# A change to a kernel

A Trainium2 kernel in raw Bass. Each change is traced through the code before it is run; then its result is given, and at the end why.

## The inputs

From the reference program:

~~~python
D_MODEL = 2048
BATCH = 1
SEQ = 256
DEPTH = 2
CHUNK = 64
Q_BLOCK = 128
N_A = DEPTH // 2
N_B = DEPTH - N_A
CONV_E = D_MODEL
CONV_WIDTH = 31
DIFF_HEADS = 8
DIFF_HEAD_DIM = 128
DIFF_QK = DIFF_HEADS * 2 * DIFF_HEAD_DIM
DIFF_V = DIFF_HEADS * 2 * DIFF_HEAD_DIM
EPS = 1e-6
DEPTH_2 = 1
SB_HEADS = 8
SB_HEAD_DIM = 128
SB_WIDTH = SB_HEADS * SB_HEAD_DIM
MLA_HEADS = 8
MLA_NOPE_DIM = 128
MLA_ROPE_DIM = 64
MLA_QK_DIM = MLA_NOPE_DIM + MLA_ROPE_DIM
MLA_V_DIM = 128
MLA_WIDTH = MLA_HEADS * MLA_V_DIM
Q_LORA_RANK = 512
KV_LORA_RANK = 256
ROPE_THETA = 10000.0
D_MIX = SB_WIDTH + MLA_WIDTH
IN_SPLITS = (SB_WIDTH, SB_WIDTH, SB_WIDTH, SB_WIDTH,
             Q_LORA_RANK, KV_LORA_RANK, MLA_ROPE_DIM, MLA_WIDTH)
D_IN = sum(IN_SPLITS)
_drawn_inputs = setup_inputs
def setup_inputs(seed=0):
    out = dict(first_inputs(seed))
    for name, value in second_inputs(seed + 1).items():
        if name != "x":
            out[name + "_2"] = value
    return out
def setup_inputs(seed=0):
    import zlib
    import numpy as np
    out = dict(_drawn_inputs(seed))
    spreads = {}
    factors = {'a_norm_g': 3.519,
     'a_ln_g': 4.238,
     'a_ln_b': 4.827,
     'kv_norm_g': 4.303,
     'k_norm_g': 5.376,
     'b_norm_g': 4.44,
     'b_q_norm_g': 5.962,
     'b_lambda': 4.225,
     'b_subln_g': 21.717,
     'q_norm_w_2': 30.462,
     'kv_norm_w_2': 19.667,
     'pre_norm_w_2': 2.962,
     'post_norm_w_2': 49.4}
    for name, (base, spread) in spreads.items():
        noise = np.random.default_rng([zlib.crc32(name.encode()), seed]).standard_normal(out[name].shape)
        drawn = base * np.exp(spread * noise) if base else spread * noise
        out[name] = __import__('jax').numpy.asarray(drawn.astype(out[name].dtype))
    for name, factor in factors.items():
        out[name] = (out[name] * factor).astype(out[name].dtype)
    return out
~~~

## The kernel

This version passes the check below. Parts that the changes do not touch are left out, as marked.

~~~python
import math
import numpy as np
import concourse.bass as bass
from concourse import mybir
from contextlib import ExitStack
F32 = mybir.dt.float32
F32R = mybir.dt.float32r
ACT = mybir.ActivationFunctionType
ALU = mybir.AluOpType
AX = mybir.AxisListType
P = 128
SEQ = 256
TT = SEQ // P
D = 2048
KT = D // P
NC = 512
# ... lines 17 to 19 left out
DH = 128
ROT = 64
HEADS = 8
# ... lines 23 to 26 left out
CHUNKS = []
# ... lines 28 to 40 left out
for part in ("sb_q", "sb_k", "sb_v", "mla_gate", "sb_gate"):
    CHUNKS += [("w_in_2", IN2[part] + j * NC, NC, UP, "B", 0) for j in range(2)]
CHUNKS += [("w_out_2", j * NC, NC, UP[8:] + UP[:8], "A", 0) for j in range(4)]
C_Z, C_OUT, C_K, C_V, C_Q, C_ZB, C_OUTB = 8, 12, 16, 20, 24, 28, 32
C_CQ, C_CKV, C_QR, C_QN, C_KN, C_VN, C_SBQ, C_SBK, C_SBV, C_MG, C_SG, C_OUT2 = 36, 37, 38, 39, 41, 43, 45, 47, 49, 51, 53, 55
TURNED = set(range(C_QN, C_VN))
BY_HEADS = {C_QR: (DH + ROT, ROT)}
BY_HEADS.update({c: (DH + ROT, DH) for c in range(C_QN, C_KN)})
# ... lines 49 to 55 stand in the diff
        order[2 * i:2 * i + 2] = [2 * n, 2 * n + 1]
# ... lines 57 to 67 stand in the diff
                       + [(g["c"] + c, i) for i in range(at, to) for c in range(2)]
# ... lines 69 to 71 left out
DONE = [max(u for u, (c, _) in enumerate(UNITS) if c == n) + 1 for n in range(NCH)]
# ... lines 73 to 84 stand in the diff
RAW_SLOT = [u % (RAW_WIDE if WIDE_FROM <= u < WIDE_TO else RAW) for u in range(NU)]
LOADS = [2 if c in BY_HEADS else 1 for c, _ in UNITS]
# ... lines 87 to 161 left out
MLA_FROM, MLA_STEP = FIRST[C_SBQ] + 3, 5
# ... lines 163 to 169 left out
EVENTS = [(f"x{j}", "direct") for j in range(8)] + [(f"y{j}", "copy") for j in range(4)]
# ... lines 171 to 187 left out
LO_NO = {n: i for i, n in enumerate([n for n, k in EVENTS if k != "copy"])}
MUL_NO = {n: i for i, n in enumerate([n for n, k in EVENTS if k == "mul"])}
COPY_NO = {n: i for i, n in enumerate([n for n, k in EVENTS if k == "copy"])}
RS = [("x", 2), ("ln", 2), ("x1", 2)] + [(f"k{j}", 8) for j in range(4)] + [(f"q{j}", 8) for j in range(3)]
# ... lines 192 to 198 stand in the diff
                ("b_subln_g", 2), ("q_norm_w_2", 4), ("kv_norm_w_2", 2)):
    ROWS[name] = (sum(k for _, k in ROWS.values()), n)
# ... lines 201 to 212 left out
moments_full moments_ready normed silu_ready x1_ready x1_kept x1_scale_ready x2_ready x2_scale_ready
# ... lines 214 to 219 stand in the diff
s_scores s_soft s_keep s_log s_keep_hi s_keep_lo s_later s_logit s_weight s_masked s_out s_out_copied
d_v_hi d_v_lo d_pt_lo
y_scaled y_squared final_ready tok0_done post_partial post_guess last_scaled last_diag last_full last_ready last_stored""".split()
def hybrid_program(nc, t, out):
    with ExitStack() as ctx:
        def sb(name, shape, dt=F32):
            return ctx.enter_context(nc.sbuf_tensor(name, shape, dt))
        S = {n: ctx.enter_context(nc.semaphore(n)) for n in SEMS}
        with nc.sbuf_tensor("x_res_r", [P, TT, D], F32R) as x_res_r:
            pass
        x_res = sb("x_res", [P, TT, D])
        with nc.sbuf_tensor("tap_products", [P, SUMS + ADDENDS, 4, SEQ], F32) as tap_products:
            pass
        hi = {"B": sb("actB_hi", [P, KT, SEQ], F32R)}
        lo = {"B": sb("actB_lo", [P, KT, SEQ], F32R)}
        with nc.sbuf_tensor("room_a", [P, KT * SEQ], F32) as room_a:
            pass
        hi["A"] = sb("actA_hi", [P, KT, SEQ], F32R)
        lo["A"] = sb("actA_lo", [P, KT, SEQ], F32R)
        with nc.sbuf_tensor("w_raw", [P, RAW_WIDE, 2 * NC], F32) as w_raw:
            pass
        sb("w_raw_room", [P, RAW, 2 * NC])
        with nc.sbuf_tensor("heads_out_r", [P, 4, TT, 2 * DH], F32R) as heads_out_r:
# ... lines 243 to 246 left out
        with nc.sbuf_tensor("stage_r", [P, 2, TT, NC], F32R) as stage_r:
            pass
        stage = sb("stage", [P, 2, TT, NC])
        with nc.sbuf_tensor("work_r", [P, 2, 384], F32R) as work_r:
            pass
        work = sb("work", [P, 2, 384])
        with nc.sbuf_tensor("probs_r", [P, 384], F32R) as probs_r:
            pass
        probs_t = sb("probs_t", [P, 384])
# ... lines 256 to 258 left out
        after = sb("after", [P, P], F32R)
# ... lines 260 to 269 left out
        with nc.sbuf_tensor("aux_r", [P, 14592], F32R) as aux_r:
            pass
        aux = sb("aux", [P, 14592])
        PS = ctx.enter_context(nc.psum_tensor("PS", [P, 8, NC], F32))
# ... lines 274 to 292 left out
        H8 = HEADS * SEQ
        qn_t, kn_t, qr_t = view(0, HEADS, SEQ), view(H8, HEADS, SEQ), view(2 * H8, HEADS, SEQ)
        v_mla, sq_t, sk_t = view(3 * H8, TT, HEADS * DH), view(4 * H8, HEADS, SEQ), view(5 * H8, HEADS, SEQ)
        v_sb, kr_t = view(6 * H8, TT, HEADS * DH), view(7 * H8, SEQ)
# ... lines 297 to 301 left out
        junk = heads_out[:, :, :, :].rearrange("p a b c -> p (a b c)")
# ... lines 303 to 317 left out
        neg_max, sums, recips, neg_r = small(4), small(4), small(4), small(2)
# ... lines 319 to 334 left out
        def gain(name, i):
            r, _ = ROWS[name]
            return gains[:, r + i:r + i + 1]
# ... lines 338 to 344 stand in the diff
            w = CHUNKS[UNITS[u][0]][2]
            if u in KEPT:
                m = KEPT.index(u)
                return (hi["B"].rearrange("p k s -> p (k s)")[:, 2 * w * m:2 * w * (m + 1)],
                        lo["B"].rearrange("p k s -> p (k s)")[:, 2 * w * m:2 * w * (m + 1)])
            n = PART_SLOT[u]
            if n < PARTS:
                return w_hi[:, n, 0:2 * w], w_lo[:, n, 0:2 * w]
            return tuple(w_more[:, 2 * (n - PARTS) + i, :] for i in range(2))
        def bank_pair(i):
            return PS[:, 4 + i, :].rearrange("p (c s) -> p c s", c=2)
        def seven_acts(n):
            return aux[:, KT * SEQ:KT * SEQ + 512 * n].rearrange("p (k t n) -> p k t n", k=2 * n, t=TT)
        def seven_acts_hi(n):
# ... lines 359 to 365 stand in the diff
                room = hi["A"].rearrange("p k s -> p (k s)") if all_r else room_a
# ... lines 367 to 369 left out
        def sum_pair(n, half):
            return sum_room(n, half, False)
# ... lines 372 to 377 stand in the diff
        def joined(c, tok):
# ... lines 379 to 396 left out
        def chunk_done(eng, c):
            eng.wait_ge(S["units_done"], DONE[c])
        def transposed(eng, name):
            eng.wait_ge(S["t_full"], T_NO[name] + 1)
# ... lines 401 to 496 left out
        def _(act):
            n_chain = [0]
            def link(ins):
                n_chain[0] += 1
                ins.then_inc(S["act_chain"], 1)
                act.wait_ge(S["act_chain"], n_chain[0])
# ... lines 503 to 566 left out
            def squares_of_output(c, j):
                for tok in range(TT):
# ... lines 569 to 574 left out
                    if c == NCH - 1:
# ... lines 576 to 580 left out
                        nc.scalar.activation(r["y"], r["ln"], ACT.Exp, scale=-0.5).then_inc(S["post_guess"], 1)
            def evacuate(c, dst, func, scale, w=None, last=True):
                if func in (ACT.Silu, ACT.Sigmoid):
                    want(SILU if func == ACT.Silu else SIGMOID)
                chunk_done(act, c)
                for tok in range(TT):
                    ins = nc.scalar.activation(dst(tok), chunk_bank(c, tok, w), func,
                                               scale=1.0 if scale is None else scale[:, tok:tok + 1])
# ... lines 589 to 598 stand in the diff
            def z_stage(j):
                return stage_at(j) if j < 2 else lambda tok: z_late[:, 2 * (j - 2) + tok, :]
            r_x, r_x1, r_x2 = root["x"]["r"], root["x1"]["r"], root["x2"]["r"]
            want(EXP_LN)
            def x_parts(j):
                hi_parts(f"x{j}", "A", 2 * j, "a_norm_g", tiles=range(2), src=lambda i: x_t[:, 2 * j + i, :])
            split(0)
            split(1)
            x_parts(1)
# ... lines 608 to 623 stand in the diff
                        nc.scalar.activation(qn_t[:, h, :], PS[:, 6, 0:SEQ], ACT.Copy)\
# ... lines 625 to 633 left out
                for g in SEVEN:
# ... lines 635 to 640 stand in the diff
                    n = SEVEN_AT[u + 2]
                    for half in range(2):
# ... lines 643 to 648 stand in the diff
                        nc.scalar.activation(seven_acts_hi(m), seven_sums(aux, m), ACT.Copy)\
                            .then_inc(S["sevens_acts_hi"], 1)
                for n, g in enumerate(SEVEN):
                    if u == DONE[g["c"] + 1] + 1 and g["c"] < C_Q:
                        act.wait_ge(S["sevens_joined"], joins(g["c"] + 1))
                        for tok in range(TT):
                            at = (g["c"] - C_V) * NC
# ... lines 656 to 877 left out
                if s == 0 and c - 1 in TURNED:
# ... lines 879 to 881 left out
                    for i in range(2):
                        at = 4 * (j % 2) + 2 * i
                        ins = nc.scalar.activation(dst[:, at:at + 2, :],
                                                   chunk_bank(c - 1, i).rearrange("p (h n) -> p h n", h=2), ACT.Copy,
                                                   scale=scale)
                    ins.then_inc(S["chunk_read_act"], 1)
# ... lines 888 to 904 stand in the diff
                        act.wait_ge(S["s_scores"], h + 1)
# ... lines 906 to 965 left out
        def _(dve):
# ... lines 967 to 969 left out
            def note(ins):
                n_chain[0] += 1
                ins.then_inc(S["dve_chain"], 1)
                return n_chain[0]
            def link(ins):
                dve.wait_ge(S["dve_chain"], note(ins))
            def split(u):
# ... lines 977 to 979 left out
                if u < HALVED:
# ... lines 981 to 984 left out
                        lo_parts("A", 0, gain_of("a_norm_g", 0), tiles=(1,), src=lambda i: x_t[:, i, :])
                    dve.wait_ge(S["w_hi_ready"], u + 1)
                    V.tensor_tensor(w_lo[:, u, w:2 * w], w_raw[:, u, w:2 * w], w_hi[:, u, w:2 * w].bitcast(F32),
                                    ALU.subtract).then_inc(S["w_lo_ready"], 1)
# ... lines 989 to 992 left out
                V.tensor_tensor(wl, w_raw[:, RAW_SLOT[u], f:2 * w], wh.bitcast(F32), ALU.subtract)\
# ... lines 994 to 999 stand in the diff
                if n >= 2:
                    dve.wait_ge(S["units_done"], [v for v in SEVEN_AT][n - 2] + 2)
# ... lines 1002 to 1004 left out
                V.tensor_tensor(t1_t3, w_raw[:, at + 1, :].rearrange("p (m n) -> p m n", m=2),
                                w_raw[:, at:at + 2, 0:NC], ALU.subtract).then_inc(S["sums_made"], 1)
# ... lines 1007 to 1043 left out
            def finish_sevens(c):
                chunk_done(dve, c)
                dve.wait_ge(S["dve_chain"], n_chain[0])
                first = c == SEVEN[IN_SEVEN[c]]["c"]
                for tok in range(TT):
# ... lines 1049 to 1054 stand in the diff
                dve.wait_ge(S["t_hi_ready"], n_hi[0])
            def lo_parts(which, k0, g, tiles=range(4), done="lo_ready", src=None):
                src = src or (lambda i: bank_pair(i // 2)[:, i % 2, :])
# ... lines 1058 to 1129 left out
                lo_parts("A", 2 * j, gain_of("a_norm_g", 2 * j), tiles=range(2), src=lambda i: x_t[:, 2 * j + i, :])
            dve.wait_ge(S["columns_loaded"], 16)
            dve.wait_ge(S["x0_loaded"], 16)
            V.tensor_scalar(hi["A"][:, 0, :], x_t[:, 0, :], gain("a_norm_g", 0), None, ALU.mult)\
                .then_inc(S["x_first_hi"], 1)
            dve.wait_ge(S["x_first_hi"], 1)
            V.scalar_tensor_tensor(lo["A"][:, 0, :], x_t[:, 0, :], gain("a_norm_g", 0),
                                   hi["A"][:, 0, :].bitcast(F32), ALU.mult, ALU.subtract).then_inc(S["x_first_lo"], 1)
# ... lines 1138 to 1219 left out
            for u, (c, s) in enumerate(UNITS):
                h, b = divmod(u - DIFF_FROM, DIFF_STEP)
                if 0 <= h < HEADS:
# ... lines 1223 to 1242 left out
                    if b == 4:
                        dve.wait_ge(S["d_out"], h + 1)
                        V.tensor_copy(heads_out[:, h % 4, :, :],
                                      PS[:, 7, :].rearrange("p (t n) -> p t n", t=TT))\
                            .then_inc(S["on_ready"], 1)
                    if b == 3:
                        dve.wait_ge(S["d_pt_copied"], h + 1)
                        V.tensor_tensor(d_probs_lo, PS[:, 6, 0:384], probs_r[:, :].bitcast(F32), ALU.subtract)\
# ... lines 1251 to 1261 stand in the diff
                        link(V.reciprocal(recips[:, 0:2], sums[:, 0:2]))
# ... lines 1263 to 1280 left out
                for n, g in enumerate(SEVEN):
                    if u == g["units"][-1] + 2:
# ... lines 1283 to 1290 stand in the diff
                    if u == DONE[g["c"]]:
# ... lines 1292 to 1355 left out
                        ins = V.tensor_tensor(lo["B"][:, at, :], conv[:, at, :], hi["B"][:, at, :].bitcast(F32),
                                              ALU.subtract)
# ... lines 1358 to 1421 left out
                    link(V.tensor_tensor(ckv_scale, root["ckv"]["r"], r_x2, ALU.mult))
# ... lines 1423 to 1428 left out
                    lo_parts("A", 4, gain_of("kv_norm_w_2", 0), tiles=range(2))
# ... lines 1430 to 1481 left out
        def _(pe):
            T = nc.tensor
            def t_free(name):
# ... lines 1485 to 1488 left out
                if kind == "copy":
                    pe.wait_ge(S["t_copied"], COPY_NO[prev] + 1)
                elif kind == "mul":
                    pe.wait_ge(S["t_multiplied"], 2 * MUL_NO[prev] + 2)
                else:
# ... lines 1494 to 1505 stand in the diff
                for f, e, q0 in pieces:
# ... lines 1507 to 1511 left out
            def staged(buf):
                return lambda tok, i: stage_r[:, buf, tok, i * P:(i + 1) * P]
# ... lines 1514 to 1537 left out
            def products(u, toks=range(TT)):
# ... lines 1539 to 1545 stand in the diff
                        pe.wait_ge(S[name], n)
                    else:
                        pe.wait_ge(S["chunk_read_act" if c - 2 not in B_CHUNKS else "y_ready"],
                                   acts_up_to(c - 2) if c - 2 not in B_CHUNKS else (c - 1) // 2)
                pe.wait_ge(S["lo_ready"], LO_NO[source[c, kts[2 * i + 1]]] + 1)
                first, last = i == 0, i == len(kts) // 2 - 1
                opens_last = False
                if c in IN_SEVEN:
                    g = SEVEN[IN_SEVEN[c]]
                    opens_last = c == g["c"] + 1 and i == min(n for n in range(8) if n not in g["quads"])
# ... lines 1556 to 1566 stand in the diff
                        ins = T.matmul(bank, al, wh[:, kk, :], start=False, stop=last and kk == 1)
                if TT - 1 in toks:
                    ins.then_inc(S["units_done"], 1)
                elif u == NU - 1:
# ... lines 1571 to 1577 stand in the diff
                opens, closes = q == 0, q == len(g["quads"]) - 1
                def act_parts(kk, tok):
# ... lines 1580 to 1585 stand in the diff
                    return [part[:, kk * NC:(kk + 1) * NC] for part in split_slot(u)]
                def weight_sums(half, m):
                    return [part[:, m * NC:(m + 1) * NC] for part in (sum_pair_hi(n, half), sum_pair_lo(n, half))]
                def one(bank, a, b, start, stop=False):
                    T.matmul(PS[:, bank, :], a[0], b[0], start=start, stop=False)
                    T.matmul(PS[:, bank, :], a[0], b[1], start=False, stop=False)
                    return T.matmul(PS[:, bank, :], a[1], b[0], start=False, stop=stop)
                def third():
# ... lines 1594 to 1621 stand in the diff
                    ins.then_inc(S["units_done"], 1)
            def turned_products(u):
                c, i = UNITS[u]
                _, _, w, kts, which, k_first = CHUNKS[c]
                pe.wait_ge(S["chunk_read_act"], acts_up_to(c - 2))
                pe.wait_ge(S["lo_ready"], LO_NO[source[c, kts[2 * i + 1]]] + 1)
# ... lines 1628 to 1674 left out
            for u, (c, s) in enumerate(UNITS):
# ... lines 1676 to 1760 left out
                for j in range(2):
                    if u == QU_AT[j]:
                        pe.wait_ge(S["qu_roped"], 1)
                        t_free(f"qu{j}")
                        for pair in range(2):
                            for tok in range(TT):
# ... lines 1767 to 1781 stand in the diff
                    if b == 0:
                        if h:
                            pe.wait_ge(S["m_out_copied"], h)
                        else:
                            pe.wait_ge(S["t_copied"], COPY_NO["qu1"] + 1)
                            pe.wait_ge(S["chunk_read_act"], acts_up_to(C_VN + 1))
                        scores(6, [(qn_t[:, h, :], kn_t[:, h, :]), (qr_t[:, h, :], kr_t[:, :])])\
                            .then_inc(S["m_scores"], 1)
# ... lines 1790 to 1796 stand in the diff
                        T.matmul(PS[:, 6, 0:SEQ], v_mla[:, 0, h * DH:(h + 1) * DH], probs_t[:, 0:SEQ],
# ... lines 1798 to 1801 left out
                if 0 <= h < HEADS:
                    if b == 0:
                        if h:
                            pe.wait_ge(S["s_log"], h)
                        else:
                            pe.wait_ge(S["m_out_copied"], HEADS)
# ... lines 1808 to 1810 left out
                    if b == 2:
# ... lines 1812 to 1817 stand in the diff
                        T.matmul(PS[:, 7, 0:384], after[:, :], keep_lo, start=False, stop=False)
                        T.matmul(PS[:, 7, P:SEQ], neg_ones[:, :], keep_lo[:, SEQ:384], start=False, stop=True)\
                            .then_inc(S["s_later"], 1)
# ... lines 1821 to 1827 stand in the diff
                    T.matmul(PS[:, 7, P:SEQ], v_sb[:, 1, h * DH:(h + 1) * DH], w[:, SEQ:384],
# ... lines 1829 to 1849 left out
def acts_up_to(c):
    return sum(1 for n in range(c + 1) if n not in BY_DVE and n not in B_CHUNKS)
# ... lines 1852 to 1862 left out
    for tok in range(TT):
        dve.wait_ge(S["y_squared"], 2 * j + tok + 1)
        ins = nc.vector.tensor_tensor(yw[:, tok, j * NC:(j + 1) * NC], chunk_bank(c, tok),
                                      post_gain[:, j * NC:(j + 1) * NC], ALU.mult)
# ... lines 1867 to 1898 left out
~~~

## The check

Each version is built for the chip and then run in the instruction-level simulator with its race detector on. The run must end, and the outputs must be finite and agree with the reference within bounds. A version can fail by a data race, a semaphore race, a deadlock, NaN or inf, wrong values, a read of memory that it has not written, or a refusal by the build. The simulator fills memory that was never written with NaN and refuses most reads of bytes that still belong to an earlier tile.

## Change 1, to the kernel above

~~~diff
--- before.py
+++ after.py
@@ -49,7 +49,15 @@
 BY_HEADS.update({c: (2 * DH, DH) for c in range(C_KN, C_SBQ)})
 NCH = len(CHUNKS)
 SEVEN = [dict(c=C_V + 2, which="A", quads=(0, 2, 4, 6), kept=0), dict(c=C_Q, which="B", quads=(3, 5), kept=1)]
-for g in SEVEN:
+LATE = [dict(c=C_SBQ, which="B", quads=(2, 4, 6), col1=(2, 3), col2=(0, 1), more=(4, 5, 7), turned="qu1"),
+        dict(c=C_SBK, which="B", quads=(3, 5), col1=(4, 5), col2=(2, 3), more=(7, 0, 1), turned="sq1"),
+        dict(c=C_SBV, which="B", quads=(3, 5), col1=(0, 1), col2=(4, 5), more=(7, 2, 3), turned="sk1")]
+LATE_BANKS = {}
+for g in LATE:
+    LATE_BANKS[g["c"]], LATE_BANKS[g["c"] + 1] = g["col1"], g["col2"]
+LATE_SUMS = max(len(g["quads"]) for g in LATE)
+LATE_PLAIN = 2 * min(len(g["quads"]) for g in LATE)
+for g in SEVEN + LATE:
     plain = [i for i in range(KT // 2) if i not in g["quads"]]
     order = [0] * KT
     for n, i in enumerate([*g["quads"], *plain]):
@@ -57,11 +65,12 @@
     for c in (g["c"], g["c"] + 1):
         CHUNKS[c] = CHUNKS[c][:3] + (order,) + CHUNKS[c][4:]
 IN_SEVEN = {c: n for n, g in enumerate(SEVEN) for c in (g["c"], g["c"] + 1)}
+IN_LATE = {c: n for n, g in enumerate(LATE) for c in (g["c"], g["c"] + 1)}
 UNITS = [(c, i) for c in range(NCH) for i in range(len(CHUNKS[c][3]) // 2)]
 for first in (C_OUT, C_OUTB):
     n = UNITS.index((first, 0))
     UNITS[n:n + 16] = [(first + c, 2 * g + i) for g in range(4) for c in range(2) for i in range(2)]
-for g in SEVEN:
+for g in SEVEN + LATE:
     n = UNITS.index((g["c"], 0))
     at, to = g["quads"][0], g["quads"][-1] + 1
     UNITS[n:n + 16] = ([(g["c"] + c, i) for c in range(2) for i in range(at)]
@@ -73,12 +82,14 @@
 JUST_DONE = {u: c for c, u in enumerate(DONE)}
 FIRST = [next(u for u, (c, _) in enumerate(UNITS) if c == n) for n in range(NCH)] + [len(UNITS)]
 NU = len(UNITS)
-for g in SEVEN:
+for g in SEVEN + LATE:
     g["units"] = [UNITS.index((g["c"], i)) for i in g["quads"]]
-SEVEN_AT = {u: n for n, u in enumerate(u for g in SEVEN for u in g["units"])}
-BY_PARTS = [n for n, g in enumerate(SEVEN) for _ in g["quads"]]
+SEVEN_AT = {u: n for n, u in enumerate(u for g in SEVEN + LATE for u in g["units"])}
+BY_PARTS = [n for n, g in enumerate(SEVEN + LATE) for _ in g["quads"]]
+LATE_FROM = sum(len(g["quads"]) for g in SEVEN)
 KEEP_PAIRS = [max(len(g["quads"]) for g in SEVEN if g["kept"] == n) for n in range(2)]
 KEEP_AT = [FIRST[C_V + 2] - 8, FIRST[C_Q] - 1]
+LATE_ACTS_AT, LATE_DIFF_AT = DONE[C_CQ - 1] + 3, DONE[C_CQ - 1] + 9
 HALF_SPLIT = {u + 1 for u in SEVEN_AT}
 RAW, RAW_WIDE, PARTS = 4, 6, 3
 WIDE_FROM, WIDE_TO = 0, 100
@@ -192,7 +203,7 @@
 RS += [("o0", 2), ("q3", 8)] + [(f"o{h}", 2) for h in range(1, HEADS)] + [("x2", 2), ("cq", 2), ("ckv", 2)]
 RS_NO = {n: i for i, (n, _) in enumerate(RS)}
 SS_NO = {n: i for i, n in enumerate([n for n, _ in RS if n not in ("x", "ln")])}
-BY_DVE = set(range(C_OUT, C_V)) | set(range(C_Q, C_ZB)) | set(range(C_OUTB, C_CQ)) | set(range(C_OUT2, NCH))
+BY_DVE = set(range(C_SBQ, C_MG)) | set(range(C_OUT, C_V)) | set(range(C_Q, C_ZB)) | set(range(C_OUTB, C_CQ)) | set(range(C_OUT2, NCH))
 ROWS = {}
 for name, n in (("a_norm_g", 16), ("a_ln_g", 16), ("a_ln_b", 16), ("a_dw_b", 16), ("kv_norm_g", 16),
                 ("b_norm_g", 16), ("pre_norm_w_2", 16), ("k_norm_g", 1), ("b_q_norm_g", 1),
@@ -214,6 +225,7 @@
 lam_in lam_exp angle_ready sines_ready
 on_ready
 sevens_whole sevens_acts sevens_acts_hi sevens_acts_lo sums_made sums_hi sums_lo sevens_first sevens_joined sevens_scaled
+late_acts late_acts_hi late_acts_lo late_diff late_diff_hi late_diff_lo late_first late_joined late_done
 d_scores d_negmax d_exp d_probs d_pt d_pt_copied d_out d_gated
 cq_scaled ckv_scaled kr_staged kr_roped qu_roped
 m_scores m_negmax m_exp m_probs m_pt m_pt_copied m_out m_out_copied
@@ -338,7 +350,8 @@
         def act_hi(which, k):
             return hi[which][:, k, :]
         def chunk_bank(c, tok, w=None):
-            return PS[:, 2 * (c % 2) + tok, 0:(w or CHUNKS[c][2])]
+            bank = LATE_BANKS[c][tok] if c in LATE_BANKS else 2 * (c % 2) + tok
+            return PS[:, bank, 0:(w or CHUNKS[c][2])]
         def w_view(ring, slot, w):
             return ring[:, slot, 0:2 * w].rearrange("p (k n) -> p k n", k=2)
         def split_slot(u):
@@ -359,7 +372,34 @@
             return aux_r[:, KT * SEQ:KT * SEQ + 512 * n].rearrange("p (m q n) -> p m q n", m=4, q=n)
         def seven_sums(room, n):
             return room[:, KT * SEQ + 2048:KT * SEQ + 2048 + 512 * n].rearrange("p (m q n) -> p m q n", m=4, q=n)
+        def flat_a(part):
+            return part["A"].rearrange("p k s -> p (k s)")
+        def late_sums(part):
+            return flat_a(part)[:, 2 * NC * 2:2 * NC * 2 + 512 * LATE_SUMS]\
+                .rearrange("p (m q n) -> p m q n", m=4, q=LATE_SUMS)
+        def late_diffs(lo_part):
+            more = (lo if lo_part else hi)
+            at, n = 4 * NC + 512 * LATE_SUMS, KT - LATE_PLAIN - 8
+            return [aux_r[:, 6 * H8 + lo_part * 8 * P:6 * H8 + (lo_part + 1) * 8 * P],
+                    flat_a(more)[:, at:at + n * P]]
+        def late_diff(lo_part, k):
+            d = k - LATE_PLAIN
+            return late_diffs(lo_part)[d // 8][:, d % 8 * P:(d % 8 + 1) * P]
+        def late_join(g, half, tok):
+            if g["c"] == C_SBV:
+                return junk[:, (2 * half + tok) * NC:(2 * half + tok + 1) * NC]
+            return stage[:, half, tok, :]
+        def late_out(g, half, tok):
+            if g["c"] == C_SBV:
+                return v_sb[:, tok, half * NC:(half + 1) * NC]
+            return stage[:, half, tok, :]
         def sum_room(n, half, all_r):
+            if n >= LATE_FROM:
+                if n % 2 == 0:
+                    return (flat_a(hi) if all_r else room_a)[:, half * 2 * NC:(half + 1) * 2 * NC]
+                late = LATE[BY_PARTS[n] - len(SEVEN)]["c"]
+                at = (1 + half) * H8 if late == C_SBV else 5 * H8 + half * 2 * NC
+                return (aux_r if all_r else aux)[:, at:at + 2 * NC]
             if n % 2:
                 return (aux_r if all_r else aux)[:, (3 * KT * SEQ + half * 2 * NC):(3 * KT * SEQ + (half + 1) * 2 * NC)]
             if SEVEN[BY_PARTS[n]]["c"] >= C_Q:
@@ -372,6 +412,8 @@
         def sum_pair_lo(n, half):
             return sum_room(n, half, True)
         def sum_pair_hi(n, half):
+            if n >= LATE_FROM and n % 2 == 0:
+                return flat_a(lo)[:, half * 2 * NC:(half + 1) * 2 * NC]
             if n % 2:
                 return heads_out_r[:, 2 * half:2 * half + 2, :, :].rearrange("p a b c -> p (a b c)")
             return stage_r[:, half, :, :].rearrange("p a b -> p (a b)")
@@ -589,10 +631,11 @@
                 if last:
                     ins.then_inc(S["chunk_read_act"], 1)
                 return ins
-            def copy_pairs(name, dst, scale, n=2):
+            def copy_pairs(name, dst, scale, banks=(4, 5)):
                 transposed(act, name)
-                for i in range(n):
-                    ins = nc.scalar.activation(dst(i), bank_pair(i), ACT.Copy, scale=scale)
+                for i, bank in enumerate(banks):
+                    ins = nc.scalar.activation(dst(i), PS[:, bank, :].rearrange("p (c s) -> p c s", c=2), ACT.Copy,
+                                               scale=scale)
                 ins.then_inc(S["t_copied"], 1)
             def stage_at(i):
                 return lambda tok: stage[:, i, tok, :]
@@ -608,16 +651,9 @@
             for u, (c, s) in enumerate(UNITS):
                 h, b = divmod(u - MLA_FROM, MLA_STEP)
                 if 0 <= h < HEADS:
-                    if b == 0:
-                        act.wait_ge(S["m_negmax"], h + 1)
-                        for tok, (f, e) in enumerate(((0, 128), (128, 384))):
-                            ins = nc.scalar.activation(work[:, h % 2, f:e], PS[:, 6, f:e], ACT.Exp,
-                                                       bias=neg_max[:, tok:tok + 1],
-                                                       accum_out=sums[:, tok:tok + 1])
-                        ins.then_inc(S["m_exp"], 1)
                     if b == 2:
                         act.wait_ge(S["m_pt"], h + 1)
-                        nc.scalar.activation(probs_t[:, :], PS[:, 7, 0:384], ACT.Copy)\
+                        nc.scalar.activation(probs_t[:, :], PS[:, 6, 0:384], ACT.Copy)\
                             .then_inc(S["m_pt_copied"], 1)
                     if b == 3:
                         act.wait_ge(S["m_out"], h + 1)
@@ -635,6 +671,15 @@
                     if u == g["units"][-1] + 2:
                         act.wait_ge(S["units_done"], u)
                         nc.scalar.activation(joined(g["c"], 0), PS[:, 4, :], ACT.Copy).then_inc(S["sevens_first"], 1)
+                for n, g in enumerate(LATE):
+                    if u == g["units"][-1] + 2:
+                        act.wait_ge(S["units_done"], u)
+                        if n < 2:
+                            transposed(act, "sq1" if n else "ckv")
+                        for tok in range(TT):
+                            ins = nc.scalar.activation(late_join(g, 0, tok), PS[:, g["more"][0], :], ACT.Copy,
+                                                       scale=r_x2[:, tok:tok + 1])
+                        ins.then_inc(S["late_first"], 1)
                 for v in splits_at(u):
                     split(v)
                 if u + 2 in SEVEN_AT:
@@ -643,6 +688,33 @@
                         act.wait_ge(S["sums_made"], 2 * n + half + 1)
                         nc.scalar.activation(sum_pair_hi(n, half), sum_pair(n, half), ACT.Copy)\
                             .then_inc(S["sums_hi"], 1)
+                h, b = divmod(u - MLA_FROM, MLA_STEP)
+                if 0 <= h < HEADS and b == 0:
+                    act.wait_ge(S["m_negmax"], h + 1)
+                    for tok, (f, e) in enumerate(((0, 128), (128, 384))):
+                        ins = nc.scalar.activation(work[:, h % 2, f:e], PS[:, 6, f:e], ACT.Exp,
+                                                   bias=neg_max[:, tok:tok + 1],
+                                                   accum_out=sums[:, tok:tok + 1])
+                    ins.then_inc(S["m_exp"], 1)
+                if u == LATE_ACTS_AT + 3:
+                    act.wait_ge(S["late_acts"], 1)
+                    chunk_done(act, C_CQ - 1)
+                    nc.scalar.activation(flat_a(hi)[:, 4 * NC:4 * NC + 512 * LATE_SUMS],
+                                         aux[:, 5 * H8:5 * H8 + 512 * LATE_SUMS], ACT.Copy)\
+                        .then_inc(S["late_acts_hi"], 1)
+                if u == LATE_DIFF_AT + 3:
+                    act.wait_ge(S["late_diff"], 1)
+                    at = 0
+                    for part in late_diffs(0):
+                        n = part.shape[-1]
+                        ins = nc.scalar.activation(part, aux[:, 4 * H8 + at:4 * H8 + at + n], ACT.Copy)
+                        at += n
+                    ins.then_inc(S["late_diff_hi"], 1)
+                for i, (m, dst, scale) in enumerate((("sq", sq_t, float(DH ** -0.5)), ("sk", sk_t, 1.0))):
+                    for j in range(2):
+                        if u == FIRST[LATE[i + 1]["c"]] + 2 + j:
+                            copy_pairs(f"{m}{j}", lambda b: dst[:, 4 * j + 2 * b:4 * j + 2 * b + 2, :], scale,
+                                       LATE[i]["col2"])
                 for n, m in enumerate(KEEP_PAIRS):
                     if u == KEEP_AT[n] + 3:
                         act.wait_ge(S["sevens_acts"], n + 1)
@@ -888,17 +960,6 @@
                 if s == 0 and C_VN < c <= C_SBQ:
                     j = c - C_VN - 1
                     evacuate(c - 1, lambda tok: v_mla[:, tok, j * NC:(j + 1) * NC], ACT.Copy, None)
-                for m, c0, dst, scale in (("sq", C_SBQ, sq_t, float(DH ** -0.5)), ("sk", C_SBK, sk_t, 1.0)):
-                    if s == 0 and c0 < c <= c0 + 2:
-                        j = c - c0 - 1
-                        transposed(act, "ckv" if m == "sq" else f"sq{j}")
-                        evacuate(c - 1, stage_at(j), ACT.Copy, r_x2)
-                    if s == 2 and c0 < c <= c0 + 2:
-                        j = c - c0 - 1
-                        copy_pairs(f"{m}{j}", lambda i: dst[:, 4 * j + 2 * i:4 * j + 2 * i + 2, :], scale)
-                if s == 0 and C_SBV < c <= C_SBV + 2:
-                    j = c - C_SBV - 1
-                    evacuate(c - 1, lambda tok: v_sb[:, tok, j * NC:(j + 1) * NC], ACT.Copy, r_x2)
                 h, b = divmod(u - SB_FROM, SB_STEP)
                 if 0 <= h < HEADS:
                     if b == 0:
@@ -994,6 +1055,10 @@
                     .then_inc(S["w_lo_ready"], 1)
             def differences(u):
                 n, at = SEVEN_AT[u], RAW_SLOT[u]
+                if n == LATE_FROM:
+                    chunk_done(dve, C_SBQ - 1)
+                if n >= LATE_FROM:
+                    dve.wait_ge(S["m_scores"], min(max(u - 3 - MLA_FROM, 0) // MLA_STEP, HEADS))
                 assert RAW_SLOT[u + 1] == at + 1
                 for v in (u, u + 1):
                     dve.wait_ge(S[f"w{RAW_SLOT[v]}_loaded"], RAW_LOADED[v])
@@ -1049,6 +1114,71 @@
                     ins = V.tensor_tensor(joined(c, tok), chunk_bank(c, tok), joined(c + 1 if first and tok else c, tok),
                                           ALU.add)
                 ins.then_inc(S["sevens_joined"], 1)
+            def late_acts(step):
+                n = 128 * LATE_SUMS
+                a = aux[:, 4 * H8:4 * H8 + 4 * n].rearrange("p (k t n) -> p k t n", t=TT, n=P)
+                a11, a12, a21, a22 = a[:, 0::2, 0, :], a[:, 1::2, 0, :], a[:, 0::2, 1, :], a[:, 1::2, 1, :]
+                sums_of = aux[:, 5 * H8:5 * H8 + 4 * n]
+                s1, s2, s3, s4 = (sums_of[:, i * n:(i + 1) * n].rearrange("p (q n) -> p q n", n=P) for i in range(4))
+                if step == 0:
+                    dve.wait_ge(S["lo_ready"], LO_NO["v3"] + 1)
+                    dve.wait_ge(S["on_ready"], HEADS)
+                    link(V.tensor_tensor(aux[:, 4 * H8:4 * H8 + 4 * n].rearrange("p (k s) -> p k s", s=SEQ),
+                                         hi["B"][:, 0:2 * LATE_SUMS, :].bitcast(F32),
+                                         lo["B"][:, 0:2 * LATE_SUMS, :].bitcast(F32), ALU.add))
+                if step == 1:
+                    link(V.tensor_tensor(s1, a21, a22, ALU.add))
+                    V.tensor_tensor(s3, a11, a21, ALU.subtract)
+                if step == 2:
+                    link(V.tensor_tensor(s2, s1, a11, ALU.subtract))
+                    V.tensor_tensor(s4, a12, s2, ALU.subtract).then_inc(S["late_acts"], 1)
+                if step == 4:
+                    dve.wait_ge(S["late_acts_hi"], 1)
+                    V.tensor_tensor(flat_a(lo)[:, 4 * NC:4 * NC + 4 * n], sums_of,
+                                    flat_a(hi)[:, 4 * NC:4 * NC + 4 * n].bitcast(F32), ALU.subtract)\
+                        .then_inc(S["late_acts_lo"], 1)
+            def late_differences(step):
+                n = KT - LATE_PLAIN
+                d, rest = (aux[:, at:at + P * n].rearrange("p (k n) -> p k n", n=P) for at in (4 * H8, 5 * H8))
+                if 0 <= step < 2:
+                    part = (lo if step else hi)["B"][:, LATE_PLAIN:KT, :].bitcast(F32)
+                    if step:
+                        dve.wait_ge(S["late_acts_lo"], 1)
+                    link(V.tensor_tensor(rest if step else d, part[:, :, 0:P], part[:, :, P:SEQ], ALU.subtract))
+                if step == 2:
+                    V.tensor_tensor(d, d, rest, ALU.add).then_inc(S["late_diff"], 1)
+                if step == 4:
+                    dve.wait_ge(S["late_diff_hi"], 1)
+                    at = 0
+                    for part, part_hi in zip(late_diffs(1), late_diffs(0)):
+                        w = part.shape[-1]
+                        ins = V.tensor_tensor(part, aux[:, 4 * H8 + at:4 * H8 + at + w], part_hi.bitcast(F32),
+                                              ALU.subtract)
+                        at += w
+                    ins.then_inc(S["late_diff_lo"], 1)
+            def join_late(n, g):
+                r0, r1 = (r_x2[:, tok:tok + 1] for tok in range(TT))
+                j00, j01, j10, j11 = (late_join(g, half, tok) for half in range(2) for tok in range(TT))
+                _, second, third = (PS[:, bank, :] for bank in g["more"])
+                dve.wait_ge(S["late_first"], n + 1)
+                note(V.scalar_tensor_tensor(j10, second, r0, j00, ALU.mult, ALU.add))
+                link(V.scalar_tensor_tensor(j01, second, r1, j01, ALU.mult, ALU.add))
+                V.scalar_tensor_tensor(j11, third, r1, j01, ALU.mult, ALU.add).then_inc(S["late_joined"], 1)
+            def finish_late(g, half):
+                r0, r1 = (r_x2[:, tok:tok + 1] for tok in range(TT))
+                j00, _, j10, j11 = (late_join(g, i, tok) for i in range(2) for tok in range(TT))
+                first, second = (PS[:, bank, :] for bank in g["col2" if half else "col1"])
+                chunk_done(dve, g["c"] + (1 if half or g["c"] == C_SBV else 0))
+                dve.wait_ge(S["dve_chain"], n_chain[0])
+                dve.wait_ge(S["late_joined"], LATE.index(g) + 1)
+                if half == 0:
+                    V.scalar_tensor_tensor(late_out(g, 0, 0), first, r0, j00, ALU.mult, ALU.add)
+                    ins = V.scalar_tensor_tensor(late_out(g, 0, 1), second, r1, j11, ALU.mult, ALU.add)
+                else:
+                    link(V.scalar_tensor_tensor(j10, second, r0, j10, ALU.mult, ALU.add))
+                    V.scalar_tensor_tensor(late_out(g, 1, 0), first, r0, j10, ALU.mult, ALU.add)
+                    ins = V.scalar_tensor_tensor(late_out(g, 1, 1), second, r1, j11, ALU.mult, ALU.add)
+                ins.then_inc(S["late_done"], 1)
             n_hi = [0]
             def hi_bank():
                 n_hi[0] += 1
@@ -1251,11 +1381,6 @@
                             .then_inc(S["d_pt_lo"], 1)
                 h, b = divmod(u - MLA_FROM, MLA_STEP)
                 if 0 <= h < HEADS:
-                    if b == 0:
-                        dve.wait_ge(S["m_scores"], h + 1)
-                        V.reduce_max(neg_max[:, 0:1], PS[:, 6, 0:128], AX.X, negate=True)
-                        V.reduce_max(neg_max[:, 1:2], PS[:, 6, 128:384], AX.X, negate=True)\
-                            .then_inc(S["m_negmax"], 1)
                     if b == 1:
                         m = h % 2
                         dve.wait_ge(S["m_exp"], h + 1)
@@ -1283,8 +1408,22 @@
                         join_sevens(n, g, 0)
                 if JUST_DONE.get(u) in IN_SEVEN:
                     finish_sevens(JUST_DONE[u])
+                for n, g in enumerate(LATE):
+                    if u == g["units"][-1] + 2:
+                        join_late(n, g)
+                    for half in range(2):
+                        if u == DONE[g["c"] + (1 if half or g["c"] == C_SBV else 0)]:
+                            finish_late(g, half)
                 for v in splits_at(u):
                     split(v)
+                h, b = divmod(u - MLA_FROM, MLA_STEP)
+                if 0 <= h < HEADS and b == 0:
+                    dve.wait_ge(S["m_scores"], h + 1)
+                    V.reduce_max(neg_max[:, 0:1], PS[:, 6, 0:128], AX.X, negate=True)
+                    V.reduce_max(neg_max[:, 1:2], PS[:, 6, 128:384], AX.X, negate=True)\
+                        .then_inc(S["m_negmax"], 1)
+                late_acts(u - LATE_ACTS_AT)
+                late_differences(u - LATE_DIFF_AT)
                 for n in range(2):
                     seven_of_acts(n, u - KEEP_AT[n])
                 for n, g in enumerate(SEVEN):
@@ -1494,12 +1633,12 @@
                     pe.wait_ge(S["lo_ready"], LO_NO[prev] + 1)
             def turn(out, src):
                 return T.transpose(out.bitcast(F32R), src, ident_r[:, :])
-            def transpose_chunk(name, src, tiles=range(4)):
+            def transpose_chunk(name, src, banks=(4, 5)):
                 t_free(name)
-                for i in tiles:
+                for i in range(4):
                     for tok in range(TT):
                         at = (i % 2) * SEQ + tok * P
-                        ins = turn(PS[:, 4 + i // 2, at:at + P], src(tok, i))
+                        ins = turn(PS[:, banks[i // 2], at:at + P], src(tok, i))
                 ins.then_inc(S["t_full"], 1)
             pieces = [(0, P, 0), (P, 3 * P, P)]
             def scores(bank, pairs):
@@ -1539,7 +1678,10 @@
                 c, i = UNITS[u]
                 _, _, w, kts, which, k_first = CHUNKS[c]
                 if i == 0 and c >= 2:
-                    if c - 2 in IN_SEVEN:
+                    if c - 2 in IN_LATE:
+                        n, second = divmod(c - C_SBK, 2)
+                        pe.wait_ge(S["late_done" if second else "late_joined"], 2 * n + 1 if second else n + 1)
+                    elif c - 2 in IN_SEVEN:
                         pe.wait_ge(S["sevens_joined"], joins(c - 2))
                     elif c - 2 in BY_DVE:
                         name, n = dve_reads(c - 2)
@@ -1556,11 +1698,16 @@
                 name_lo, n_lo = LO_READY[u]
                 pe.wait_ge(S[name_lo], n_lo)
                 wh, wl = (part.rearrange("p (k n) -> p k n", k=2) for part in split_slot(u))
+                second_late = c in IN_LATE and c != LATE[IN_LATE[c]]["c"]
+                if second_late:
+                    pe.wait_ge(S["late_diff_lo"], 1)
                 for kk in range(2):
                     k = k_first + kts[2 * i + kk]
                     for tok in toks:
                         ah = hi[which][:, k, tok * P:(tok + 1) * P]
                         al = lo[which][:, k, tok * P:(tok + 1) * P]
+                        if second_late and tok == 0:
+                            ah, al = late_diff(0, k), late_diff(1, k)
                         bank = chunk_bank(c, tok)
                         T.matmul(bank, ah, wh[:, kk, :], start=(first or opens_last and tok == 1) and kk == 0, stop=False)
                         T.matmul(bank, ah, wl[:, kk, :], start=False, stop=False)
@@ -1571,7 +1718,11 @@
                     ins.then_inc(S["tok0_done"], 1)
             def seven_products(u):
                 c, i = UNITS[u]
-                g = SEVEN[IN_SEVEN[c]]
+                late = c in IN_LATE
+                g = LATE[IN_LATE[c]] if late else SEVEN[IN_SEVEN[c]]
+                banks = (g["more"][0], *g["col1"], g["col2"][0], g["col2"][1], *g["more"][1:]) if late else \
+                    (4, 0, 1, 2, 7, 5, 6)
+                bank1, bank2, bank4, bank3, bank5, bank6, bank7 = banks
                 second = c - g["c"]
                 n, q = SEVEN_AT[u - second], g["quads"].index(i)
                 kts, which = CHUNKS[c][3], g["which"]
@@ -1580,6 +1731,8 @@
                     k = kts[2 * i + kk]
                     return [part[which][:, k, tok * P:(tok + 1) * P] for part in (hi, lo)]
                 def act_sums(m):
+                    if late:
+                        return [late_sums(part)[:, m - 1, q, :] for part in (hi, lo)]
                     pairs = KEEP_PAIRS[g["kept"]]
                     return [part[:, m - 1, q, :] for part in (seven_acts_hi(pairs), seven_sums(aux_r, pairs))]
                 def weight_parts(kk):
@@ -1594,28 +1747,34 @@
                     v = u + 1 - second
                     name_lo, n_lo = LO_READY[v]
                     pe.wait_ge(S[name_lo], n_lo)
-                    return one(2, act_sums(4), [part[:, NC:2 * NC] for part in split_slot(v)], i == 0)
+                    return one(bank3, act_sums(4), [part[:, NC:2 * NC] for part in split_slot(v)], i == 0)
                 name_lo, n_lo = LO_READY[u]
                 if not second:
                     if i == 0:
                         pe.wait_ge(S["chunk_read_act"], acts_up_to(c - 2))
-                    if opens:
+                    if opens and late:
+                        pe.wait_ge(S["on_ready"], HEADS)
+                        pe.wait_ge(S["t_copied"], COPY_NO[g["turned"]] + 1)
+                        pe.wait_ge(S["late_acts_lo"], 1)
+                        if IN_LATE[c]:
+                            pe.wait_ge(S["late_done"], 2 * IN_LATE[c])
+                    elif opens:
                         pe.wait_ge(S["t_copied"], COPY_NO["k3"] + 1)
                         pe.wait_ge(S["sevens_acts_lo"], g["kept"] + 1)
                     pe.wait_ge(S["lo_ready"], LO_NO[source[c, kts[2 * i + 1]]] + 1)
                     pe.wait_ge(S[name_lo], n_lo)
-                    one(4, act_parts(0, 0), weight_parts(0), opens, closes)
-                    one(0, act_parts(1, 0), weight_parts(1), i == 0)
+                    one(bank1, act_parts(0, 0), weight_parts(0), opens, closes)
+                    one(bank2, act_parts(1, 0), weight_parts(1), i == 0)
                     pe.wait_ge(S["sums_lo"], 2 * n + 1)
-                    one(7, act_sums(1), weight_sums(0, 0), opens, closes)
-                    ins = one(6, act_sums(3), weight_sums(0, 1), opens, closes)
+                    one(bank5, act_sums(1), weight_sums(0, 0), opens and not late, closes and not late)
+                    ins = one(bank7, act_sums(3), weight_sums(0, 1), opens, closes)
                     if i:
                         ins = third()
                     ins.then_inc(S["units_done"], 1)
                 else:
                     pe.wait_ge(S["sums_lo"], 2 * n + 2)
-                    one(5, act_sums(2), weight_sums(1, 0), opens, closes)
-                    ins = one(1, act_parts(1, 1), weight_sums(1, 1), i == 0)
+                    one(bank6, act_sums(2), weight_sums(1, 0), opens, closes)
+                    ins = one(bank4, act_parts(1, 1), weight_sums(1, 1), i == 0)
                     if i == 0:
                         pe.wait_ge(S["chunk_read_act"], acts_up_to(c - 2))
                         ins = third()
@@ -1767,15 +1926,16 @@
                                 at, f = pair * SEQ + tok * P, (2 * j + pair) * P
                                 ins = turn(PS[:, 4, at:at + P], qu_stage_r[:, tok, f:f + P])
                         ins.then_inc(S["t_full"], 1)
-                for m, c0 in (("sq", C_SBQ), ("sk", C_SBK)):
-                    if s == 2 and c0 < c <= c0 + 2:
-                        j = c - c0 - 1
-                        pe.wait_ge(S["chunk_read_act"], acts_up_to(c - 1))
-                        transpose_chunk(f"{m}{j}", staged(j))
+                for i, m in enumerate(("sq", "sk")):
+                    for j in range(2):
+                        if u == FIRST[LATE[i + 1]["c"]] + 2 + j:
+                            pe.wait_ge(S["late_done"], 2 * i + 2)
+                            transpose_chunk(f"{m}{j}", staged(j), LATE[i]["col2"])
                 for m, c0 in (("mg", C_MG), ("sg", C_SG)):
                     if u in HG_AT[m]:
                         j = HG_AT[m].index(u)
                         pe.wait_ge(S["chunk_read_act"], acts_up_to(c0 + j))
+                        pe.wait_ge(S["late_done"], 2 * len(LATE))
                         transpose_chunk(f"{m}{j}", staged(j))
                 h, b = divmod(u - MLA_FROM, MLA_STEP)
                 if 0 <= h < HEADS:
@@ -1790,7 +1950,7 @@
                     if b == 2:
                         pe.wait_ge(S["m_probs"], h + 1)
                         for i in range(3):
-                            ins = turn(PS[:, 7, i * P:(i + 1) * P], work_r[:, h % 2, i * P:(i + 1) * P])
+                            ins = turn(PS[:, 6, i * P:(i + 1) * P], work_r[:, h % 2, i * P:(i + 1) * P])
                         ins.then_inc(S["m_pt"], 1)
                     if b == 3:
                         pe.wait_ge(S["m_pt_copied"], h + 1)
@@ -1812,6 +1972,8 @@
                         pe.wait_ge(S["s_keep_hi"], h + 1)
                         if h:
                             pe.wait_ge(S["s_out_copied"], h)
+                        else:
+                            pe.wait_ge(S["late_joined"], len(LATE))
                         T.matmul(PS[:, 7, 0:384], after[:, :], keep_hi, start=True, stop=False)
                         T.matmul(PS[:, 7, P:SEQ], neg_ones[:, :], keep_hi[:, SEQ:384], start=False, stop=False)
                         pe.wait_ge(S["s_keep_lo"], h + 1)
@@ -1821,7 +1983,7 @@
                 h, b = divmod(u - SB_FROM - SB_STEP, SB_STEP)
                 if 0 <= h < HEADS and b == 1:
                     pe.wait_ge(S["s_masked"], h + 1)
-                    pe.wait_ge(S["chunk_read_act"], acts_up_to(C_SBV + 1))
+                    pe.wait_ge(S["late_done"], 2 * len(LATE))
                     w = sb_weight(h)
                     T.matmul(PS[:, 7, 0:SEQ], v_sb[:, 0, h * DH:(h + 1) * DH], w[:, 0:SEQ],
                              start=True, stop=False)
~~~

### Trace

1. Inventory, in diff order.
   - LATE adds three seven-product groups over chunks 45/46, 47/48 and 49/50, with quads (2,4,6), (3,5), (3,5) and their own banks. CHUNKS order, UNITS and SEVEN_AT are extended.
   - BY_DVE gains 45..50. Nine `late_*` semaphores are added, and `chunk_bank` follows LATE_BANKS.
   - Rooms are laid in actA, aux, heads_out and stage.
   - `copy_pairs` and `transpose_chunk` take banks.
   - ACT: MLA transposes are read from bank 6, exp moves behind the splits, and late_first, late hi parts and sq/sk copies are added. The sq, sk and v evacuations go.
   - DVE: `differences` waits, late_acts, late_differences, join_late, finish_late; the max moves behind the splits.
   - PE: slot waits, diff operands, banks, transposes, bank 7 waits.

2. Units. Call FIRST[45] F. Group 0 is 45:0,1, 46:0,1, then 45:2 at F+4, 46:2 at F+5, and quads at F+4, F+8, F+12. Chunks 47 and 49 start at F+16 and F+32. Group 1 quads sit at F+22 and F+26, group 2 at F+38 and F+42. LATE_FROM = 4+2 = 6, so n = 6..8, 9..10, 11..12. Unit 7 is never a quad, so a plain unit closes the col banks, and units 0 open them.

3. Algebra. The tuple unpacks as bank1=more[0], bank2/bank4=col1, bank3/bank5=col2, bank6/bank7=more[1:]. `join_late` makes j10=r0(P1+P6) and j11=r1(P1+P6+P7). Finish makes P1+P2, j11+P4, j10+P5+P3, j11+P5. Bank5 also gathers plain A2·B. Does that spoil column 2, token 0? `if second_late and tok == 0: ah, al = late_diff(0, k)` puts (A1-A2)·B in bank3, so the sum is A1·B. All four outputs are right. `opens and not late` keeps bank5 from being cleared, since unit 0 opened it with start.

4. Tiles. The order gives quads tiles 0..5 (or 0..3), and late_acts sums 2*LATE_SUMS=6 tiles. LATE_PLAIN=4, and the differences cover 4..15, twelve tiles: eight in aux_r, four in actA. Flat actA holds 0..2048 weight sums, 2048..3584 act sums, 3584..4096 differences, ending at 4096 exactly. The aux halves are 12288..13312 and 13312..14336, short of kr_t.

5. Is actA still holding cq and ckv (tiles 0..5) when weight sums land there? `if n == LATE_FROM: chunk_done(dve, C_SBQ - 1)` waits for their last reader. The act sums and differences use tiles 8..15, and ACT waits `chunk_done(act, C_CQ - 1)` for the chunk that read them; the lo side follows through late_acts_hi.

6. The differences lie in the v_sb area. Is v_sb written while PE still reads them? For C_SBV both halves wait chunk 50 (`g["c"] == C_SBV` adds 1), after the last such product. Joins go to junk meanwhile, once units_done covers n=11, whose hi part used heads_out. Closed.

7. Odd sums: n=7 and 9 use 5*H8, read out before sk copies at F+34. n=11 writes H8..H8+1024 and 2*H8..+1024, heads 0..3 of kn_t and qr_t, while MLA still runs. The guard is `min(max(u - 3 - MLA_FROM, 0) // MLA_STEP, HEADS)`: u=F+38, MLA_FROM=F+3, 32//5=6. Six heads' scores are done and four are needed. Can it deadlock? Head 5's scores are issued at F+28, ten units before the split target. No.

8. Banks. Chunk 47 (4,5) waits late_joined 1; 48 (2,3) late_done 1; 49 (0,1) late_joined 2; 50 (4,5) late_done 3; 51 (2,3) late_joined 3; 52 (0,1) late_done 5. Each matches the reader of those banks. Group 0 opens 4,5,7 after qu1's copy and on_ready 8. Group 1 opens 7,0,1 after sq1's copy and late_done 2; group 2 opens 7,2,3 after sk1's copy and late_done 4. The sq transposes into (0,1) wait late_done 2, and the sk ones into (2,3) late_done 4.

9. MLA now uses bank 6 only. Its transposes follow m_probs, hence m_exp, the last reader of the scores; the output product follows m_pt_copied. The first SB write of bank 7 waits late_joined 3, made at F+44. SB cannot start usefully before m_out_copied 8, near F+41, so this does not look circular; SB_FROM is left out.

10. Stage. Late_first waits the ckv or sq1 transpose before writing stage, and j10 and j11 follow late_first. The sq transposes wait late_done 2, covering both halves. Group 2 leaves stage alone.

11. DVE dependencies on its own results: step 0 of late_acts links, s1 links, s2 links. s3 has no increment of its own, but s4 follows it, and the Trainium skill on PSUM says the VectorE queue is strict FIFO; ACT waits on s4. Late differences link twice and step 1 waits late_acts_lo before overwriting the sums. In join_late, j10 is noted, and finish waits the whole dve_chain plus late_joined. The in-place reads of j00 and j10 are therefore ordered.

12. Moved max and exp. DVE's splits wait only for heads at least eight units back, and ACT's sums_made wait follows those; the max still precedes exp through m_negmax. No cycle appears.

13. Other deadlock candidates: late_acts step 0 waits lo_ready for v3 and on_ready 8, both incremented by DVE itself, at DONE[35]+3. Where v3 and head 7 fall in the loop is left out. Likewise any caller passing `n=` to copy_pairs is left out.

14. Slots: `assert RAW_SLOT[u + 1] == at + 1` needs u%4 != 3 beyond unit 100. All late quads are even offsets from F; the parts before F appear even in count. BY_DVE no longer counts acts for 45..50, matching the removed evacuations. MG/SG transposes wait late_done 6, so gated outputs do not overwrite actA sums or differences early, and v_sb readers wait the same.

15. Weighing. No printed line gives a fault. The riskiest new access is n=11 writing over kn_t and qr_t during MLA; the m_scores wait of 6 closes it. Some risk stays in the left-out schedule constants behind late_acts. The forecast is a pass.

Verdict before the run: it passes the check (chance of passing: 73 in 100).

### Result

The version passed the check. It also gave the right result on a Trainium2 chip.

## Why change 1 passed

A near version deadlocked:

~~~text
DeadlockException: Deadlock detected!
simulate(): machine quiescent with 38 timeline(s) still parked — deadlock:
  core 0 I-1231: parked on SemWait { wait: SyncWait { sync_type: semaphore, id: 125, ant_name: Some("units_done"), wait_mode: sem_ge_imm, wait_value: Some(4), wait_reg: None }, receive_overhead_ns: 8 }
  core 0 I-3696: parked on SemWait { wait: SyncWait { sync_type: semaphore, id: 187, ant_name: Some("late_acts_lo"), wait_mode: sem_ge_imm, wait_value: Some(1), wait_reg: None }, receive_overhead_ns: 7 }
[cut]
~~~

From that version to this one:

~~~diff
--- before.py
+++ after.py
@@ -1141,5 +1141,5 @@
                 n = KT - LATE_PLAIN
                 d, rest = (aux[:, at:at + P * n].rearrange("p (k n) -> p k n", n=P) for at in (4 * H8, 5 * H8))
-                if step < 2:
+                if 0 <= step < 2:
                     part = (lo if step else hi)["B"][:, LATE_PLAIN:KT, :].bitcast(F32)
                     if step:
~~~

`late_differences(u - LATE_DIFF_AT)` is called on every trip of the Vector loop, so `step` is negative on every trip before `LATE_DIFF_AT`. The printed version enters its first branch only under `if 0 <= step < 2:`. Steps 0 and 1 then fall at `DONE[C_CQ - 1]` + 9 and + 10. `late_acts(4)`, issued on the same engine at + 7, has by then been queued to increment `late_acts_lo`.

The near version had `if step < 2:`. A negative step is truthy, so the first trip would reach `dve.wait_ge(S["late_acts_lo"], 1)`. The only printed increment of that semaphore stands later in the same Vector stream, so the wait can never be met.

The message matches: I-3696 is parked on `late_acts_lo` for value 1. It does not name the engine; by the code I-3696 is likely the Vector wait. I-1231, parked on `units_done` for 4, is likely a consequence, since products need low parts that Vector no longer makes.

The deciding rule comes from the code: a wait cannot stand ahead of its only increment on one in-order instruction stream. The Trainium skill's architecture page adds that each engine has its own instruction stream and that engines synchronise only through semaphores.

The trace in hindsight. The forecast was right. Step 11 came nearest: it read that step 1 "waits late_acts_lo before overwriting the sums", but never ran the call for trips before `LATE_DIFF_AT`, where the lower bound `0 <=` matters. Step 13 listed deadlock candidates and left this one out. The recounts hold: 2048, 3584 and 4096 in flat actA, 32//5=6 for n=11, and F+44 for the last join. Steps 9, 13 and 14 leaned on left-out lines: `SB_FROM`, the places of v3 and head 7, and the parity of units before F. The result settles those doubts for this build, and the chip run gave the right result as well.

To carry over. When a change adds a helper called on every loop trip with an offset step, evaluate its guards for negative steps too, and check that no wait is issued ahead of its only increment on the same engine.
